# A change to a kernel

A Trainium2 kernel in raw Bass. Each change is traced through the code before it is run; then its result is given, and at the end why.

## The inputs

From the reference program:

~~~python
D_MODEL = 1024
BATCH = 1
SEQ = 256
DEPTH = 1
HEAD_DIM = 128
N_HEADS_MOBA = 8
N_HEADS_GDN = 8
MOBA_WIDTH = N_HEADS_MOBA * HEAD_DIM
GDN_WIDTH = N_HEADS_GDN * HEAD_DIM
MOBA_BLOCK = 256
MOBA_TOPK = 3
MOBA_Q_CHUNK = 32
GDN_CHUNK = 64
CONV_WIDTH = 4
ROPE_THETA = 10000.0
D_FF = -(-8 * D_MODEL // (3 * 256)) * 256
PLE_DIM = 256
EPS = 1e-6
IN_SIZES = (MOBA_WIDTH, MOBA_WIDTH, MOBA_WIDTH, 3 * GDN_WIDTH, GDN_WIDTH,
            N_HEADS_GDN, N_HEADS_GDN, D_MODEL, D_MODEL)
IN_SPLITS = tuple(int(s) for s in np.cumsum(IN_SIZES)[:-1])
IN_WIDTH = int(sum(IN_SIZES))
MEM_LEN = 256
DA_HEADS = 4
DA_QK_DIM = 64
DA_V_DIM = 2 * DA_QK_DIM
DA_WIDTH = DA_HEADS * DA_V_DIM
QK_WIDTH = DA_HEADS * 2 * DA_QK_DIM
POOL_WINDOWS = (2, 4, 8, 16)
POOL_GROUPS = len(POOL_WINDOWS)
POOL_WIDTH = D_MODEL - DA_WIDTH
POOL_GROUP_DIM = POOL_WIDTH // POOL_GROUPS
MIX_WIDTH = DA_WIDTH + POOL_WIDTH
IN_WIDTH_2 = 2 * QK_WIDTH + DA_WIDTH + POOL_WIDTH
ROPE_THETA_2 = 500000.0
def setup_inputs(seed=0):
    out = dict(first_inputs(seed))
    for name, value in second_inputs(seed + 1).items():
        if name != "x":
            out[name + "_2"] = value
    return out
def setup_inputs(seed=0):
    import zlib
    import numpy as np
    out = dict(_drawn_inputs(seed))
    spreads = {}
    factors = {'g_mix_pre_2': 4.329,
     'lambda_q1_2': 8.0,
     'lambda_k1_2': 4.389,
     'lambda_q2_2': 3.741,
     'lambda_k2_2': 2.784,
     'g_subln_2': 8.0,
     'g_mix_post_2': 5.521,
     'g_x_pre_2': 6.352,
     'g_mem_2': 4.304,
     'g_x_post_2': 19.439,
     'g_ffn_pre_2': 12.866,
     'g_ffn_post_2': 31.523}
    for name, (base, spread) in spreads.items():
        noise = np.random.default_rng([zlib.crc32(name.encode()), seed]).standard_normal(out[name].shape)
        drawn = base * np.exp(spread * noise) if base else spread * noise
        out[name] = __import__('jax').numpy.asarray(drawn.astype(out[name].dtype))
    for name, factor in factors.items():
        out[name] = (out[name] * factor).astype(out[name].dtype)
    return out
~~~

## The kernel

This version passes the check below. Parts that the changes do not touch are left out, as marked.

~~~python
from contextlib import ExitStack
import numpy as np
import concourse.bass as bass
from concourse import mybir
F32 = mybir.dt.float32
F32R = mybir.dt.float32r
I32 = mybir.dt.int32
ALU = mybir.AluOpType
ACT = mybir.ActivationFunctionType
AX = mybir.AxisListType
P = 128
SEQ = 256
NT = SEQ // P
D = 1024
KD = D // P
HD = 128
GH = 4
FF = 2816
KF = FF // P
# ... lines 20 to 28 left out
UNIT = 1024
# ... lines 30 to 39 left out
def constant_tables():
    i = np.arange(P)
    row, col = i[:, None], i[None, :]
# ... lines 43 to 68 left out
    def mark(self, *name):
        self.n += 1
        if name:
            self.names[name] = self.n
        return self.sem, 1
    def __call__(self, *name):
        return self.sem, (self.known[name] if self.known else 1)
def schedule():
# ... lines 77 to 90 left out
    s += [("xq",), ("cross",), ("xo",), ("norm", "x"), ("next", "x")]
    s += [("ffn", 2, c) for c in range(6)] + [("down", 2), ("norm", "ffn2")]
    return s
FILLING = {("decay", 0): [("moba", 0, 0)], ("tok", 0): [("moba", 0, 1)], ("feat", 0): [("moba", 0, 2)],
           ("att", 0): [("z", 0)], ("inv", 0): [("z", 1), ("ga", 0)],
           ("decay", 1): [("moba", 1, 0)], ("tok", 1): [("moba", 1, 1)], ("feat", 1): [("moba", 1, 2)],
# ... lines 97 to 103 stand in the diff
            ("cross",): [(("xkv", 3), 0, 4)]}
HEAD = 6
TAIL = 5
INPUT = {("proj_b",): ("yb",), ("w_out",): ("merge",), ("ffn", 1, 0): ("next", "mix"), ("ple_gate",): ("next", "ffn1"),
         ("in2", 0): ("next", "ple"), ("xq",): ("next", "mix2"), ("xo",): ("cross",), ("ffn", 2, 0): ("next", "x")}
SCHEDULE = schedule()
def weight_units(w):
    def columns(m, c0, n=512):
        per = UNIT // n
# ... lines 113 to 117 left out
    def of(step):
# ... lines 119 to 129 left out
        if kind == "ffn":
            n = 512 if step[2] < FF // 512 else FF % 512
            gate, up = ("w_ffn_gate", "w_ffn_up") if step[1] == 1 else ("w_gate_2", "w_up_2")
# ... lines 133 to 139 left out
    for step in SCHEDULE:
        if step in EMBEDDED:
# ... lines 142 to 147 left out
def build(nc, a, out, known):
# ... lines 149 to 151 left out
    UNITS = weight_units(w)
    FIRST, LAST = {}, {}
    NUMBER = {}
    for n, (step, j, _) in enumerate(UNITS):
        FIRST.setdefault(step, n)
        LAST[step] = n
        NUMBER[step, j] = n
# ... lines 159 to 162 left out
    SLOT, BEFORE = [], []
# ... lines 164 to 172 left out
    FREED = [next((n for n in range(len(UNITS)) if BEFORE[n] > u), len(UNITS)) for u in range(len(UNITS))]
    ENTRY = {n: o for o in (SCAN, GATE, OUT) for n in [next(n for n in range(OPENED[o], len(UNITS)) if SLOT[n] >= SPLIT)]}
    ctx = ExitStack()
    with ctx:
# ... lines 177 to 180 left out
        def place(name, shape, dt=F32, offset=None):
            size = 4 * int(np.prod(shape[1:]))
            if offset is None:
                offset = at[0]
                at[0] += -(-size // 32) * 32
            return nc.alloc_sbuf_tensor_at(name, list(shape), dt, offset=offset)
# ... lines 187 to 196 stand in the diff
        yL = place("yL", [P, KD, SEQ], F32R)
        B = at[0]
        hH = place("hH", [P, KF, SEQ], F32R, Y)
        hL = place("hL", [P, KF, SEQ], F32R, Y + KF * SEQ * 4)
        def big(name, kb, shape, dt=F32):
            return place(name, shape, dt, B + int(kb * KB))
# ... lines 203 to 227 left out
        S = big("S", 72, [P, GH, HD])
# ... lines 229 to 233 left out
        sil = big("sil", 36, [P, NT, 512])
        hm = big("hm", 40, [P, NT, 512])
# ... lines 236 to 239 left out
        mem = big("mem", 60, [P, NT, D])
        xkT = big("xkT", 68, [P, KD, SEQ])
        lnm = big("lnm", 68, [P, KD])
        lnp = big("lnp", 72, [P, D])
        xv = big("xv", 76, [P, NT, D])
# ... lines 245 to 250 stand in the diff
        qk2 = big("qk2", 8, [P, NT, 2, 2 * GH, 64])
        v2 = big("v2", 16, [P, NT, GH, HD])
        u2 = big("u2", 20, [P, NT, 512])
# ... lines 254 to 275 left out
        ident, tri, ones = square(0), square(1), square(2)
# ... lines 277 to 282 left out
            at_ = base_t + 2 * NT * HD + ROPE2 + n * HALF
            return table[:, at_:at_ + HALF]
# ... lines 285 to 291 stand in the diff
        def each(ap, n):
            return ap.unsqueeze(1).to_broadcast([ap.shape[0], n, ap.shape[1]])
        ss = tiny(8)
        rv = tiny(16)
        rt = tiny(16)
        rstd0 = tiny(2)
        rstd_m = tiny(2)
        rstd_p = tiny(2)
        rstd_h = tiny(2)
# ... lines 301 to 315 left out
        rq2, kinv, kbr, vshare, less = tiny(8), tiny(8), tiny(8), tiny(8), tiny(4)
        warmth, rates0 = tiny(1), tiny(1)
        mx, nm, rs, ri = tiny(16), tiny(16), tiny(16), tiny(16)
        lam = tiny(4)
        posf = tiny(2)
        ang, kk, sn, cs = tiny(16), tiny(16), tiny(16), tiny(16)
# ... lines 322 to 327 stand in the diff
        pos_i = big("pos_i", 58, [P, NT], I32)
        psr = place("psr", [4, P], F32, Y + 12 * KB + 512)
        r2t = [place(f"r2t{n}", [P, 4 * GH * ROPE2], F32, Y + 10 * KB + 512 * n) for n in range(4)]
        L = [ctx.enter_context(nc.psum_tensor(f"L{n}", [P, 512], F32)) for n in range(4)]
        Q = [ctx.enter_context(nc.psum_tensor(f"Q{n}", [P, 512], F32)) for n in range(4)]
        diff_banks = [[Q[0], Q[1], Q[2]], [Q[3], L[0], L[2]]]
        tensor_done, scalar_done, vector_done = sem("tensor_done"), sem("scalar_done"), sem("vector_done")
        w_landed = [sem(f"w_landed{n}") for n in range(RAW)]
        last_gained = sem("last_gained")
        w_hi_there, w_lo_there, w_used = sem("w_hi_there"), sem("w_lo_there"), sem("w_used")
        PE = Done(tensor_done, known.get("pe"))
        AC = Done(scalar_done, known.get("act"))
        VE = Done(vector_done, known.get("dve"))
# ... lines 341 to 343 left out
        landed = {n: sem(f"{n}_landed") for n in load_names}
        stored = sem("stored")
        def fed(step, units=None):
            return w_used, (LAST[step] if units is None else NUMBER[step, units - 1]) + 1
# ... lines 348 to 350 left out
        def row(ap, n):
            return ap.rearrange("(o d) -> o d", o=1).to_broadcast([P, n])
# ... lines 353 to 358 stand in the diff
            pair = Q[2:4] if (gr, part) == (0, 1) else L[2 * (part % 2):2 * (part % 2) + 2]
            return pair[ct // 2][:, (ct % 2) * SEQ:(ct % 2 + 1) * SEQ]
        @block.sync
        def _(sp):
            for t in range(NT):
                sp.dma_start(x0[:, t, :], a["x"][0][t * P:(t + 1) * P, :]).then_inc(landed[f"x{t}"], 16)
            for n, (step, _, src) in enumerate(UNITS):
                if n >= RAW:
                    sp.wait_ge(w_lo_there, n - RAW + 1)
                dst = raw[:, n % RAW, :].rearrange("p (k n) -> p k n", k=src.shape[1])
                sp.dma_start(dst, src).then_inc(w_landed[n % RAW], 16)
                if n == RAW - 1:
                    sp.dma_start(ba_raw.rearrange("p (k n) -> p k n", k=KD),
                                 w["w_in"][:, COL["ba"]:COL["ba"] + 16].rearrange("(k p) n -> p k n", p=P)).then_inc(landed["ba"], 16)
                    sp.dma_start(dtb, row(a["dt_bias"][0], 8)).then_inc(landed["dtb"], 16)
                    sp.dma_start(alog, row(a["a_log"][0], 8)).then_inc(landed["alog"], 16)
                    sp.dma_start(gnorm, row(a["gdn_norm"][0], HD)).then_inc(landed["gnorm"], 16)
# ... lines 376 to 382 left out
        def _(pool):
            for n in range(len(UNITS)):
                pool.wait_ge(w_hi_there, n + 1)
                for half in range(2):
                    cc = slice(half * UNIT // 2, (half + 1) * UNIT // 2)
                    hi, lo = halves[SLOT[n]]
# ... lines 389 to 394 left out
        def _(pe):
            mm, turn = nc.tensor.matmul, nc.tensor.transpose
# ... lines 397 to 400 left out
            def unit(n, k):
                hi, lo = halves[SLOT[n]]
                return hi.rearrange("p (k n) -> p k n", k=k), lo.rearrange("p (k n) -> p k n", k=k)
            def column_unit(step, j, banks, n=512, sH=uH, sL=uL, tiles=range(NT), ks=None, used=1):
                n0 = NUMBER[step, j]
                per = UNIT // n
                ks = range(per) if ks is None else ks
                if 0 in tiles and 0 in ks:
                    pe.wait_ge(w_lo_there, n0 + 1)
                wH, wL = unit(n0, per)
                k_tiles, k0 = KD, (j % (KD // per)) * per
                if len(tiles) == 2:
                    for i in ks:
                        k = k0 + i
                        for t in tiles:
                            last = split_mm(banks[t][:, 0:n], sH[:, k, t * P:(t + 1) * P], sL[:, k, t * P:(t + 1) * P],
                                            wH[:, i, :], wL[:, i, :], k == 0, k == k_tiles - 1)
                else:
                    t = tiles[0]
                    for i in range(per):
                        k = k0 + i
                        last = split_mm(banks[t][:, 0:n], sH[:, k, t * P:(t + 1) * P], sL[:, k, t * P:(t + 1) * P],
                                        wH[:, i, :], wL[:, i, :], k == 0, k == k_tiles - 1)
                if 1 in tiles and per - 1 in ks:
                    if used:
                        last.then_inc(w_used, used)
                elif 1 not in tiles and k == k_tiles - 1:
                    last.then_inc(*PE.mark(step, "first tile"))
            def row_piece(step, j, t, c, sH, sL, k_tiles):
                n0 = NUMBER[step, j]
                if t == 0 and c == 0:
                    pe.wait_ge(w_lo_there, n0 + 1)
                wH, wL = unit(n0, 2)
# ... lines 434 to 510 left out
            def skewed_columns(first, second, first_banks, second_banks):
# ... lines 512 to 528 left out
                column_unit(first[0], first[1] + 1, first_banks, tiles=(1,))
                bank_free(source, 1, 1)
                for j in range(2):
                    column_unit(second[0], second[1] + j, second_banks, tiles=(1,), used=0)
                wait_low(source, 1, 1)
# ... lines 534 to 539 stand in the diff
                      ("moba", 0, 1): ([L[0], L[1]], [VE(("conv", 0, 2), "taps done")]),
                      ("moba", 1, 1): ([L[0], L[1]], [VE(("conv", 1, 2), "taps done")]),
                      ("moba", 0, 2): ([L[2], L[3]], [VE(("moba", 0, 0), "rope", 1)]),
# ... lines 543 to 550 left out
            def fill(step, i, ks=None):
                n = FIRST[FILLING[step][0]] + i
                f, j = next((f, n - FIRST[f]) for f in FILLING[step] if FIRST[f] <= n <= LAST[f])
                banks, free_ = inside[f]
# ... lines 555 to 592 left out
            def embed():
                pe.wait_ge(*VE(("p",), "lo"))
                for k in range(2):
                    n = NUMBER[("ple",), k]
                    pe.wait_ge(w_lo_there, n + 1)
                    wH, wL = unit(n, 2)
# ... lines 599 to 612 left out
            def keys(step, banks, between=None):
                for pair in range(2):
                    if pair and between:
                        between()
                    for k in range(KD):
                        n0 = NUMBER[step, k // 2]
                        if pair == 0 and k % 2 == 0:
                            pe.wait_ge(w_lo_there, n0 + 1)
                        wH, wL = unit(n0, 2)
# ... lines 622 to 679 left out
            def conv(gr, part, inside_=None):
                step = ("conv", gr, part)
                n0 = FIRST[step]
# ... lines 683 to 760 left out
            for step in SCHEDULE:
# ... lines 762 to 885 left out
                elif kind == "inv":
# ... lines 887 to 889 left out
                    def place(bank, d, t, pair):
                        c0 = (2 * t + pair) * HALF
                        return bank[d, c0:c0 + HALF]
# ... lines 893 to 982 left out
                        keys(step, [L[0], L[2]], last_probs)
                elif kind == "ffn":
# ... lines 985 to 1029 stand in the diff
                    else:
                        for c in range(2):
                            for j in range(KF - TAIL, KF):
                                row_piece(step, j, 1, c, hH, hL, KF)
                elif kind == "in2":
# ... lines 1035 to 1037 left out
                    elif c == 3:
# ... lines 1039 to 1042 left out
                        pe.wait_ge(landed["psc"], 16)
                        turn(Q[3][:, 0:4], psr[:, :], ident[0:4, 0:4]).then_inc(*PE.mark(("pool",), "scale"))
                        heads2(0)
                    elif c == 2:
                        pe.wait_ge(*AC(("in2", 1), 1))
                        pe.wait_ge(*VE(("in2", 1), "rope", 1))
                        for j in range(4):
                            if j == 2:
                                pe.wait_ge(*VE(("pool",), "scale"))
                                heads2(1)
                            column_unit(step, j, [L[1], L[3]])
                        pe.wait_ge(landed["poolm"], 16)
# ... lines 1055 to 1062 left out
                elif kind == "diff":
                    pe.wait_ge(*AC(("heads2",), "heads", 3))
                    banks = diff_banks
# ... lines 1066 to 1124 left out
        def _(act):
            made = [0]
            copy, actf = nc.scalar.copy, nc.scalar.activation
            def split_up_to(n):
                while made[0] < min(n, len(UNITS)):
                    u = made[0]
                    act.wait_ge(w_landed[u % RAW], 16 * (u // RAW + 1))
                    if BEFORE[u] >= 0:
                        act.wait_ge(w_used, BEFORE[u] + 1)
                    opened = ENTRY.get(u)
                    if opened == SCAN:
                        act.wait_ge(*PE(("scan", 1), "o", 1))
                        act.wait_ge(*VE(("scan", 1), "sum", 1))
                    elif opened == GATE:
                        act.wait_ge(*VE(("e",), "e", 3))
                    elif opened == OUT:
                        act.wait_ge(*VE(("dnorm",), "da", 2 * GH - 1))
                    copy(halves[SLOT[u]][0], raw[:, u % RAW, :]).then_inc(w_hi_there, 1)
                    made[0] += 1
# ... lines 1144 to 1152 left out
            def split_freed(step, j):
                split_up_to(FREED[NUMBER[step, j]])
# ... lines 1155 to 1164 left out
            def heads2(part):
                dst = dkT if part else dqT
                for pair in range(2):
                    b = 2 * part + pair
                    act.wait_ge(*PE(("heads2",), "turned", b))
                    actf(dst[:, 2 * pair:2 * pair + 2, :], Q[b][:].rearrange("p (h d) -> p h d", h=2), ACT.Copy,
                         scale=1.0 if part else 0.125).then_inc(*AC.mark(("heads2",), "heads", b))
            def cross_heads(t):
                act.wait_ge(*PE(("cross",), "turned", t, 1))
                actf(cqT[:, 4:8, t * P:(t + 1) * P], Q[1][:].rearrange("p (k n) -> p k n", k=4), ACT.Copy, scale=1.0 / 16).then_inc(*AC.mark(("cross",), "heads", t))
            def cross_exp(t):
                for i in range(GH):
                    n_ = t * GH + i
                    act.wait_ge(*VE(("cross",), "max", t, i // 2))
                    actf(cp[:, t, i, :], L[2 * t + i // 2][:, (i % 2) * SEQ:(i % 2 + 1) * SEQ], ACT.Exp,
                         bias=nm[:, n_:n_ + 1], accum_out=rs[:, n_:n_ + 1]).then_inc(*AC.mark(("cross",), "exp", t, i))
            def cross_probs(t):
                for j in range(2):
                    act.wait_ge(*PE(("cross",), "probs turned", t, j))
                    copy(cpT[:, j, :, t * P:(t + 1) * P], Q[2 * t + j][:].rearrange("p (h d) -> p h d", h=GH)).then_inc(*AC.mark(("cross",), "probs", t, j))
            def cross_hi(t):
                for c in range(2):
                    act.wait_ge(*PE(("cross",), "out", t, c))
                    copy(uH[:, 4 * c:4 * c + 4, t * P:(t + 1) * P], Q[2 * t + c][:].rearrange("p (h d) -> p h d", h=4)).then_inc(*AC.mark(("cross",), "hi", t, c))
            def kept(what, t, c):
                act.wait_ge(*VE(("norm", what), "next", t, c))
                copy(h[:, t, c * 512:(c + 1) * 512], L[2 * t + c][:]).then_inc(*AC.mark(("norm", what), "kept", t, c))
            def square_sum(what, t):
                act.wait_ge(*AC(("norm", what), "kept", t, 1))
                actf(tmp[:, t, :], h[:, t, :], ACT.Square, accum_out=ss[:, 4 + t:5 + t]).then_inc(*AC.mark(("next", what), "hss", t))
            def row_sum(what, b):
                t, c = b // 2, b % 2
                src_step = SOURCE[what]
                act.wait_ge(*(PE(src_step, "bank", b) if b < 3 else fed(src_step)))
                cc = slice(c * 512, (c + 1) * 512)
                if what == "ple":
# ... lines 1201 to 1206 stand in the diff
                actf(cv, cv, ACT.Silu).then_inc(*AC.mark(("conv", gr, part), "silu"))
            def load(name, dst, src, *waits, **how):
                for wt in waits:
                    act.wait_ge(*wt)
                act.dma_start(dst, src, **how).then_inc(landed[name], 16)
            def parameters(what):
                done = VE(("norm", what), "next", 1, 1)
                if what == "mix":
                    load("gA_ffn1", gA[:], row(a["ln_post_ffn"][0], D), done)
                    load("p", pt[:], tokens(a["p"][0, 0]))
                    load("lnp", lnp[:], row(a["ln_ple"][0], D))
                    load("pos", pos_i[:], a["positions_2"][0].rearrange("(t p) -> p t", p=P), allow_slow_non_contiguous=True)
                    for n, v_ in enumerate(("lambda_q1_2", "lambda_k1_2", "lambda_q2_2", "lambda_k2_2")):
                        act.dma_start(lamv[:, n, :], row(a[v_], 64)).then_inc(landed["lamv"], 16)
                if what == "ffn1":
                    load("gB_ple", gB[:], row(a["g_mix_pre_2"], D), done)
                    load("gA_mix2", gA[:], row(a["g_mix_post_2"], D))
                if what == "ple":
                    load("gB_mix2", gB[:], row(a["g_x_pre_2"], D), done)
                    load("psc", psr[:], a["pool_scale_2"].rearrange("(g c) -> g c", c=P))
                    load("wpool", wpool[:], a["w_pool_2"].rearrange("g c d -> c g d"))
                    load("gsub", gsub[:], row(a["g_subln_2"], HD))
                    load("poolm", poolm[:].rearrange("p a b c -> p (a b c)"), a["pool_table"])
                if what == "mix2":
                    load("gA_x", gA[:], row(a["g_x_post_2"], D), done)
                    load("gB_x", gB[:], row(a["g_ffn_pre_2"], D))
                if what == "x":
                    load("gA_ffn2", gA[:], row(a["g_ffn_post_2"], D), done)
# ... lines 1235 to 1239 left out
            consumed = 0
            for step in SCHEDULE:
                kind = step[0]
                if step in LAST:
                    consumed = max(consumed, LAST[step] + 1)
# ... lines 1245 to 1317 left out
                elif kind == "moba":
                    _, gr, part = step
# ... lines 1320 to 1329 left out
                elif kind == "att":
                    gr = step[1]
                    outs = [qTa[:, 0:2, :], qTa[:, 2:4, :], kTa[:, 0:2, :], kTa[:, 2:4, :]]
                    for b in range(4):
                        act.wait_ge(*PE(step, "turned", b))
                        actf(outs[b], Q[b][:].rearrange("p (h d) -> p h d", h=2), ACT.Copy,
                             scale=float(HD) ** -0.5 if b < 2 else 1.0).then_inc(*AC.mark(step, "heads", b))
# ... lines 1337 to 1354 left out
                elif kind in ("z", "ga", "gb"):
# ... lines 1356 to 1359 left out
                    banks = {"z": ((0, 1), (2, 3)), "ga": ((0, 1), (0, 1)), "gb": ((2, 3), (0, 1))}[kind][c]
# ... lines 1361 to 1363 left out
                elif kind == "inv":
# ... lines 1365 to 1375 left out
                    for odd, of in enumerate(diagonal):
                        turned = Q[2][of, :].rearrange("p (n b d) -> p n b d", n=NT * 2, b=2)
# ... lines 1378 to 1381 left out
                elif kind == "scan":
# ... lines 1383 to 1387 left out
                    for t in range(NT):
                        act.wait_ge(*PE(step, "o", t))
                        ot = Q[t][:].rearrange("p (h d) -> p h d", h=GH)
                        actf(sq[t][:], ot, ACT.Square).then_inc(*AC.mark(step, "sq", t))
# ... lines 1392 to 1405 left out
                elif kind == "merge":
# ... lines 1407 to 1409 left out
                    split_freed(("proj_b",), 7)
# ... lines 1411 to 1413 left out
                elif kind in ("w_out", "ple_gate"):
                    split_freed(step, KD - TAIL - 1)
# ... lines 1416 to 1422 stand in the diff
                        act.wait_ge(landed["lnm"], 16)
                        for j in range(4):
                            act.wait_ge(*PE(("mem",), "turned", j))
                            for i in range(2):
                                k = 2 * j + i
                                last = actf(mH[:, k, :], Q[j][:, i * SEQ:(i + 1) * SEQ], ACT.Copy, scale=lnm[:, k:k + 1])
                            last.then_inc(*AC.mark(("mem",), "hi", j))
                        split_past(step, 5)
                        act.wait_ge(*PE(("p",), "turned"))
                        copy(pH[:], Q[3][:].rearrange("p (k n) -> p k n", k=2)).then_inc(*AC.mark(("p",), "hi"))
                        split_past(step, 8)
                        act.wait_ge(*fed(("ple",)))
                        for b in range(4):
                            actf(xv[:, b // 2, b % 2 * 512:(b % 2 + 1) * 512], Q[b][:], ACT.Square, scale=D ** -0.5,
                                 accum_out=ss_p[:, b:b + 1]).then_inc(*AC.mark(("e",), "ss", b))
# ... lines 1438 to 1485 left out
                        square_sum(what, 1)
                elif kind == "ffn":
# ... lines 1488 to 1522 stand in the diff
                    def projected(t):
                        src = L[(0, 1, 1, 0)[c] + 2 * t][:]
# ... lines 1525 to 1530 left out
                        actf(dst, src, ACT.Copy, scale=rstd_h[:, t:t + 1]).then_inc(*AC.mark(step, t))
                    if c == 0:
                        split_past(step, 1)
                        for t in range(NT):
                            act.wait_ge(*VE(("next", "ple"), "rstd", t))
# ... lines 1536 to 1538 left out
                            if t == 0:
                                act.wait_ge(*PE(step, "first tile"))
                                projected(0)
                                split_past(step, 3)
                        act.wait_ge(*fed(step))
# ... lines 1544 to 1638 left out
        def _(dve):
            V = nc.vector
            def v(ins, *name):
                ins.then_inc(*VE.mark(*name))
                dve.wait_ge(vector_done, VE.n)
# ... lines 1644 to 1648 left out
            def tt(out_, x_, y_, op, *name):
                v(V.tensor_tensor(out_, x_, y_, op), *name)
# ... lines 1651 to 1655 left out
            def stt(out_, x_, s_, y_, op0, op1, *name):
                v(V.scalar_tensor_tensor(out=out_, in0=x_, scalar=s_, in1=y_, op0=op0, op1=op1), *name)
# ... lines 1658 to 1684 left out
            def heads(bank, n=GH):
                return bank[:].rearrange("p (h d) -> p h d", h=n)
# ... lines 1687 to 1700 left out
            def gained(what, b):
                c = b % 2
                dve.wait_ge(*AC(("norm", what), "ss", b))
                v(V.tensor_tensor(L[b][:], L[b][:], gA[:, c * 512:(c + 1) * 512], ALU.mult))
            def root(what, t):
                if RES[what][0]:
                    dve.wait_ge(*AC(("norm", what), "ss", 2 * t + 1))
                    ts(rv[:, t:t + 1], ss[:, 2 * t:2 * t + 1], ss[:, 2 * t + 1:2 * t + 2], EPS, ALU.add, ALU.add)
                    rsqrt_one(rstd_o[:, t:t + 1], rv[:, t:t + 1])
            def added(what, t, half):
# ... lines 1711 to 1718 left out
                else:
                    dve.wait_ge(*AC(step, "gate", t, half))
                    v(V.tensor_tensor(L[b][:], L[b][:], e[:, t, cc], ALU.mult))
                    v(V.tensor_tensor(to, L[b][:], h[:, t, cc], ALU.add), *name)
            def scaled(what, t, half):
# ... lines 1724 to 1729 stand in the diff
                    ts(rv[:, t:t + 1], ss[:, 4 + t:5 + t], 1.0 / D, EPS, ALU.mult, ALU.add)
                    rsqrt_one(rstd_h[:, t:t + 1], rv[:, t:t + 1], ("next", what), "rstd", t)
            def roped(step, t):
                _, gr, part = step
                if t == 0:
                    dve.wait_ge(*fed(step))
                    if gr == 1 and part == 0:
                        dve.wait_ge(*PE(("att", 0), "turned", 3))
# ... lines 1738 to 1760 left out
            for step in SCHEDULE:
# ... lines 1762 to 1775 left out
                        vector_next(V.tensor_scalar(xn0[:, 1, cc], x0[:, 1, cc], rstd0[:, 1:2], None, ALU.mult), step, "scaled", 1, j)
# ... lines 1777 to 1783 left out
                                vector_next(V.tensor_scalar(uH[:, k, :], Q[j][:, i * SEQ:(i + 1) * SEQ], gain0[:, k:k + 1], None, ALU.mult), step, "hi", k)
# ... lines 1785 to 1794 left out
                    v(V.tensor_copy(baT[0:16, :], Q[0][0:16, 0:SEQ]), step, "turned")
# ... lines 1796 to 1804 left out
                elif kind == "conv":
                    _, gr, part = step
# ... lines 1807 to 1857 left out
                elif kind == "moba":
                    _, gr, part = step
# ... lines 1860 to 1888 left out
                elif kind == "att":
# ... lines 1890 to 1912 left out
                    for b in range(2):
                        dve.wait_ge(*AC(step, "hi", b))
                        k0 = gr * GH + 2 * b
# ... lines 1916 to 2022 left out
                elif kind == "next":
# ... lines 2024 to 2040 left out
                    else:
                        added(what, 1, 1)
                        scaled(what, 1, 1)
                        lo_half(step, 1, 0)
                    lo_half(step, 1, 1)
                    row_root(what, 0)
                    row_root(what, 1)
# ... lines 2048 to 2074 stand in the diff
                            dve.wait_ge(*AC(("mem",), "hi", j))
                            for i in range(2):
                                k = 2 * j + i
                                stt(mL[:, k, :], Q[j][:, i * SEQ:(i + 1) * SEQ], lnm[:, k:k + 1], mH[:, k, :].bitcast(F32),
                                    ALU.mult, ALU.subtract, *((("mem",), "lo", j) if i else ()))
                        dve.wait_ge(*AC(("p",), "hi"))
                        tt(pL[:], heads(Q[3], 2), pH[:].bitcast(F32), ALU.subtract, ("p",), "lo")
                        dve.wait_ge(landed["lnp"], 16)
                        for t in range(NT):
                            dve.wait_ge(*AC(("e",), "ss", 2 * t + 1))
# ... lines 2085 to 2089 left out
                        dve.wait_ge(landed["pos"], 16)
# ... lines 2091 to 2109 left out
                elif kind == "in2":
# ... lines 2111 to 2114 left out
                    for t in range(NT):
# ... lines 2116 to 2118 left out
                        c_, s_ = each(cs3[:, t, :], 2 * GH), each(sn3[:, t, :], 2 * GH)
# ... lines 2120 to 2200 left out
def kernel(**inputs):
# ... lines 2202 to 2210 left out
    _, known = program({})
    nc, _ = program(known)
    r = run_bass_kernel_spmd(nc, [arrays], core_ids=[0])
    return r.results[0]["out"]
~~~

## The check

Each version is built for the chip and then run in the instruction-level simulator with its race detector on. The run must end, and the outputs must be finite and agree with the reference within bounds. A version can fail by a data race, a semaphore race, a deadlock, NaN or inf, wrong values, a read of memory that it has not written, or a refusal by the build. The simulator fills memory that was never written with NaN and refuses most reads of bytes that still belong to an earlier tile. The race detector takes semaphore waits and drains, with what follows from them, as order. Queue order serves between TensorE's matmuls and transposes, except in the row-tile case below; on another engine it does not order a compute instruction's write after an earlier compute instruction's read, whatever the distance. It also counts as data races, when nothing orders them, two engines on one PSUM bank and 32-partition quadrant, reads included; two matmuls from different row tiles of one tiling mode into one bank and quadrant; and two Pool instructions in which different Q7 cores both read or both write the same 16 partitions, the cores being counted from each operand's start partition. A wait on an engine's compute instruction covers its earlier compute instructions. Most reads of SBUF or PSUM bytes last written under another tensor's name are refused, padding included.

## Change 1, to the kernel above

~~~diff
--- before.py
+++ after.py
@@ -97,7 +97,9 @@
            ("att", 1): [("ga", 1)], ("inv", 1): [("gb", 0), ("gb", 1)],
            ("yb",): [("proj_a",)]}
 INSIDE = {f for fs in FILLING.values() for f in fs}
-ROW_ORDER = {("out2",): (4, 5, 6, 7, 0, 1, 2, 3)}
+ROW_ORDER = {("out2",): (4, 5, 6, 7, 0, 1, 2, 3),
+             ("down", 1): (*range(4, FF // P), 0, 1, 2, 3),
+             ("down", 2): (*range(4, FF // P), 0, 1, 2, 3)}
 EMBEDDED = {("down", 1): [(("down", 1), 0, 9), (("ple",), 0, 2), (("down", 1), 9, 22)],
             ("dnorm",): [(("xkv", 2), 0, 4), (("out2",), 0, 4)],
             ("out2",): [(("out2",), 4, 8)],
@@ -187,10 +189,10 @@
         raw = place("raw", [P, RAW, UNIT])
         w_hi = place("w_hi", [P, SPLIT, UNIT], F32R)
         w_lo = place("w_lo", [P, SPLIT, UNIT], F32R)
-        uH = place("uH", [P, KD, SEQ], F32R)
-        uL = place("uL", [P, KD, SEQ], F32R)
+        uu = place("uu", [P, 2, KD, SEQ], F32R)
+        uH, uL = uu[:, 0], uu[:, 1]
         table = place("table", [P, 5 * P + 2 * NT * HD + ROPE2 + LEVELS * HALF])
-        small = place("small", [P, 960])
+        small = place("small", [P, 960 + SEQ])
         at[0] += (base - at[0]) % SPAN
         Y = at[0]
         yH = place("yH", [P, KD, SEQ], F32R)
@@ -245,6 +247,7 @@
         mH = big("mH", 84, [P, KD, SEQ], F32R)
         mL = big("mL", 92, [P, KD, SEQ], F32R)
         pt = big("pt", 52, [P, NT, PLE])
+        small_part = big("small_part", 54, [P, 4, SEQ])
         pH = big("pH", 54, [P, PLE // P, SEQ], F32R)
         pL = big("pL", 56, [P, PLE // P, SEQ], F32R)
         poolm = big("poolm", 0, [P, 4, NT, SEQ])
@@ -285,7 +288,7 @@
         free = [0]
         def tiny(n):
             free[0] += n
-            assert free[0] <= 960
+            assert free[0] <= 960 + SEQ
             return small[:, free[0] - n:free[0]]
         def over(ap, n):
             return ap.unsqueeze(2).to_broadcast([P, ap.shape[1], n])
@@ -322,6 +325,7 @@
         snr, csr = kk, ang
         psc = tiny(4)
         r1, floor = tiny(8), tiny(8)
+        row_h = tiny(SEQ)
         baH = big("baH", 36, [P, KD, 16], F32R)
         baL = big("baL", 37, [P, KD, 16], F32R)
         baT = big("baT", 64, [P, SEQ])
@@ -353,6 +357,11 @@
         SOURCE = {"mix": ("w_out",), "ffn1": ("down", 1), "ple": ("ple_gate",), "mix2": ("out2",), "x": ("xo",), "ffn2": ("down", 2)}
         RES = {"mix": ("ln_post_mix", "ln_pre_ffn"), "ffn1": ("ln_post_ffn", None), "ple": (None, "g_mix_pre_2"),
                "mix2": ("g_mix_post_2", "g_x_pre_2"), "x": ("g_x_post_2", "g_ffn_pre_2"), "ffn2": ("g_ffn_post_2", None)}
+        gates = Q
+        def ups(c):
+            return L if c < 5 else Q[2:4]
+        def hidden_part(f):
+            return sil[:, f // 2, (f % 2) * SEQ:(f % 2 + 1) * SEQ]
         def conv_bank(gr, part, ct):
             if (gr, part) == (0, 0):
                 return L[ct][:, 0:SEQ]
@@ -534,6 +543,11 @@
                 column_unit(first[0], first[1] + 2, first_banks, tiles=(1,))
                 column_unit(first[0], first[1] + 3, first_banks, tiles=(1,), used=3)
                 for j in range(2, 4):
+                    if j == 3 and first[0][0] == "ffn":
+                        for t in range(NT):
+                            pe.wait_ge(*VE(source, "rstd", t))
+                            last = mm(Q[0][:, t * P:(t + 1) * P], rstd_h[:, t:t + 1].to_broadcast([P, P]), ident, start=True, stop=True)
+                        last.then_inc(*PE.mark(first[0], "row"))
                     column_unit(second[0], second[1] + j, second_banks)
             inside = {("moba", 0, 0): ([L[2], L[3]], [VE(("conv", 0, 1), "taps done")]),
                       ("moba", 1, 0): ([L[2], L[3]], [VE(("conv", 1, 1), "taps done")]),
@@ -985,45 +999,62 @@
                     _, blk, c = step
                     n = 512 if c < 5 else 256
                     half = (LAST[step] + 1 - FIRST[step]) // 2
-                    if c > 1:
-                        pe.wait_ge(*AC(("ffn", blk, c - 1), "silu", 1))
                     if c == 0:
                         skewed_columns((step, 0), (step, half), [L[0], L[2]], [L[1], L[3]])
                         continue
-                    for j in range(half):
-                        column_unit(step, j, [Q[0], Q[1]] if c == 1 else [L[0], L[2]], n)
-                    if c > 0:
-                        prev = ("ffn", blk, c - 1)
-                        pe.wait_ge(*VE(prev, "hidden", 1))
-                        for j in range(2):
-                            for i in range(2):
-                                for t in range(NT):
-                                    last = turn(Q[2 * (c % 2) + j][:, i * SEQ + t * P:i * SEQ + (t + 1) * P],
-                                                hm[:, t, (2 * j + i) * P:(2 * j + i + 1) * P], ident)
-                            last.then_inc(*PE.mark(prev, "turned", j))
-                    for j in range(half, 2 * half):
-                        column_unit(step, j, [L[1], L[3]] if c < 5 else [Q[1], Q[0]], n)
+                    prev = ("ffn", blk, c - 1)
+                    per = UNIT // n
+                    for j in range(2 * half):
+                        n0 = NUMBER[step, j]
+                        pe.wait_ge(w_lo_there, n0 + 1)
+                        wH, wL = unit(n0, per)
+                        banks = gates if j < half else ups(c)
+                        for i in range(per):
+                            k = (j % half) * per + i
+                            for f in range(n // P):
+                                if k == 0:
+                                    if j == 0 and c == 1:
+                                        pe.wait_ge(*VE(prev, "row"))
+                                    elif j == 0:
+                                        pe.wait_ge(*AC(prev, "silu", f))
+                                    elif c == 1:
+                                        pe.wait_ge(*VE(prev, "hidden", 1))
+                                    elif c == 5:
+                                        pe.wait_ge(*AC(prev, "silu", 2 + f))
+                                    else:
+                                        pe.wait_ge(*VE(prev, "lo", f))
+                                feature = slice(f * P, (f + 1) * P)
+                                if k < KD - 1:
+                                    mm(banks[f][:].rearrange("p (a n) -> p a n", a=2), wH[:, i, feature], uu[:, :, k, :], start=k == 0, stop=False)
+                                    last = mm(banks[f][:, 0:SEQ], wL[:, i, feature], uH[:, k, :], start=False, stop=False)
+                                else:
+                                    mm(banks[f][:, 0:SEQ], wL[:, i, feature], uH[:, k, :], start=False, stop=False)
+                                    last = mm(banks[f][:].rearrange("p (a n) -> p a n", a=2), wH[:, i, feature], uu[:, :, k, :], start=False, stop=True)
+                        last.then_inc(w_used, 1)
                 elif kind == "down":
                     blk = step[1]
-                    prev = ("ffn", blk, 5)
-                    pe.wait_ge(*AC(prev, "silu", 1))
-                    free_ = [VE(("ffn", blk, 4), "hidden", t) for t in range(NT) for _ in range(2)]
+                    prev = ("ffn", blk, 0)
+                    free_ = [VE(("ffn", blk, 4), "lo", b) for b in range(4)]
                     for k in range(KF - TAIL):
                         if k == 1:
-                            pe.wait_ge(*VE(prev, "hidden", 1))
-                            for i in range(2):
-                                for t in range(NT):
-                                    last = turn(Q[0][:, i * SEQ + t * P:i * SEQ + (t + 1) * P], hm[:, t, i * P:(i + 1) * P], ident)
-                            last.then_inc(*PE.mark(prev, "turned", 0))
-                        elif k == 3 and blk == 1:
-                            pe.wait_ge(*VE(prev, "lo", 0))
+                            pe.wait_ge(*AC(("ffn", blk, 5), "silu", 1))
+                            for j in range(2):
+                                for i in range(2):
+                                    for t in range(NT):
+                                        last = turn(Q[j][:, i * SEQ + t * P:i * SEQ + (t + 1) * P],
+                                                    hm[:, t, (2 * j + i) * P:(2 * j + i + 1) * P], ident)
+                                last.then_inc(*PE.mark(prev, "turned", j))
+                        elif k == 4 and blk == 1:
+                            pe.wait_ge(*VE(prev, "lo", 1))
+                            pe.wait_ge(*VE(("ffn", blk, 5), "lo", 1))
                             turn_tiles(("mem",), mem, range(4), lambda j, t: AC(("mem",), "scaled", t))
                         elif k == 6 and blk == 1:
                             turn_embedding()
                         elif k == 9 and blk == 1:
                             embed()
                         row_unit(step, k, hH, hL, KF, free_ if k == 0 else None)
-                    pe.wait_ge(*VE(prev, "lo", 0))
+                    pe.wait_ge(*VE(prev, "lo", 1))
+                    pe.wait_ge(*VE(("ffn", blk, 5), "lo", 1))
                     row_tail(step, hH, hL, KF, KF - TAIL, 0)
                     if blk == 1:
                         row_tail(step, hH, hL, KF, KF - TAIL, 1, following(step))
@@ -1201,6 +1232,13 @@
                     actf(L[b][:], L[b][:], ACT.Sigmoid).then_inc(*AC.mark(("norm", what), "gate", t, c))
                 else:
                     actf(hg[:, t, cc], L[b][:], ACT.Square, scale=D ** -0.5, accum_out=ss[:, b:b + 1]).then_inc(*AC.mark(("norm", what), "ss", b))
+            def up_parts(step, count):
+                act.wait_ge(*fed(step))
+                for f in range(count):
+                    copy(small_part[:, f, :], ups(step[2])[f][:, SEQ:]).then_inc(*AC.mark(step, "up part", f))
+            def hidden_high(step, f):
+                act.wait_ge(*VE(step, "hidden", f))
+                copy(hH[:, 4 * step[2] + f, :], ups(step[2])[f][:, 0:SEQ]).then_inc(*AC.mark(step, "hi", f))
             def silu(gr, part):
                 act.wait_ge(*VE(("conv", gr, part), "taps done"))
                 cv = C[:, part * GH:(part + 1) * GH, :]
@@ -1416,7 +1454,15 @@
                     if kind == "ple_gate":
                         parameters("ffn1")
                 elif kind == "down":
-                    prev = ("ffn", step[1], 5)
+                    blk = step[1]
+                    up_parts(("ffn", blk, 5), 2)
+                    for f in range(2):
+                        hidden_high(("ffn", blk, 5), f)
+                    split_up_to(FREED[FIRST[step] - 1])
+                    for j in range(2):
+                        prev = ("ffn", blk, 0)
+                        act.wait_ge(*PE(prev, "turned", j))
+                        copy(hH[:, 2 * j:2 * j + 2, :], Q[j][:].rearrange("p (k n) -> p k n", k=2)).then_inc(*AC.mark(prev, "hi", j))
                     if step[1] == 1:
                         split_past(step, 2)
                         act.wait_ge(w_used, CLOSED[SCAN] + 1)
@@ -1488,35 +1534,39 @@
                     _, blk, c = step
                     n = 512 if c < 5 else 256
                     half = (LAST[step] + 1 - FIRST[step]) // 2
+                    if c == 0:
+                        split_up_to(FREED[FIRST[step] + half - 1] - 1)
+                        act.wait_ge(*fed(step, half))
+                        act.wait_ge(*VE(("next", "mix" if blk == 1 else "x"), "rstd", 1))
+                        for t in range(NT):
+                            actf(sil[:, t, :], L[2 * t][:], ACT.Silu, scale=rstd_h[:, t:t + 1]).then_inc(*AC.mark(step, "silu", t))
+                        split_freed(step, 2 * half - 2)
+                        parameters("mix" if blk == 1 else "x")
+                        split_up_to(FREED[consumed - 1] - 1)
+                        continue
+                    if c > 1:
+                        up_parts(("ffn", blk, c - 1), 4)
+                    for f in range(4 if c > 1 else 0):
+                        hidden_high(("ffn", blk, c - 1), f)
+                        if f < half:
+                            split_up_to(FREED[FIRST[step] + f] - (f == half - 1))
                     split_up_to(FREED[FIRST[step] + half - 1] - 1)
                     act.wait_ge(*fed(step, half))
-                    if c > 0:
-                        act.wait_ge(*VE(("ffn", blk, c - 1), "hidden", 1))
-                    else:
-                        act.wait_ge(*VE(("next", "mix" if blk == 1 else "x"), "rstd", 1))
-                    for t in range(NT):
-                        gate = Q[t] if c == 1 else L[2 * t]
-                        actf(sil[:, t, 0:n], gate[:, 0:n], ACT.Silu, scale=rstd_h[:, t:t + 1]).then_inc(*AC.mark(step, "silu", t))
-                    if c == 0:
-                        split_freed(step, 2 * half - 2)
-                        parameters("mix" if blk == 1 else "x")
-                    todo = ([c - 1] if c > 0 else []) + ([5] if c == 5 else [])
-                    for c_ in todo:
-                        prev = ("ffn", blk, c_)
-                        if c_ == 5:
-                            split_up_to(FREED[FIRST[("down", blk)] - 1])
-                        elif (blk, c) == (1, 1):
-                            act.wait_ge(landed["mem"], 16)
-                            for t in range(NT):
-                                actf(xv[:, t, :], mem[:, t, :], ACT.Square, accum_out=ss[:, 4 + t:5 + t]).then_inc(*AC.mark(("mem",), "ss", t))
-                        elif (blk, c) == (1, 3):
-                            for t in range(NT):
-                                act.wait_ge(*VE(("mem",), "rstd", t))
-                                actf(mem[:, t, :], mem[:, t, :], ACT.Copy, scale=rstd_m[:, t:t + 1]).then_inc(*AC.mark(("mem",), "scaled", t))
-                        for j in range(2 if c_ < 5 else 1):
-                            act.wait_ge(*PE(prev, "turned", j))
-                            bank = Q[2 * ((c_ + 1) % 2) + j]
-                            copy(hH[:, 4 * c_ + 2 * j:4 * c_ + 2 * j + 2, :], bank[:].rearrange("p (k n) -> p k n", k=2)).then_inc(*AC.mark(prev, "hi", j))
+                    for f in range(n // P):
+                        copy(small_part[:, f, :], gates[f][:, SEQ:]).then_inc(*AC.mark(step, "gate part", f))
+                    for f in range(n // P):
+                        act.wait_ge(*VE(step, "gate", f))
+                        actf(hidden_part(f), gates[f][:, 0:SEQ], ACT.Silu).then_inc(*AC.mark(step, "silu", f))
+                        if f == 1:
+                            split_up_to(FREED[FIRST[step] + half])
+                    if (blk, c) == (1, 1):
+                        act.wait_ge(landed["mem"], 16)
+                        for t in range(NT):
+                            actf(xv[:, t, :], mem[:, t, :], ACT.Square, accum_out=ss[:, 4 + t:5 + t]).then_inc(*AC.mark(("mem",), "ss", t))
+                    elif (blk, c) == (1, 3):
+                        for t in range(NT):
+                            act.wait_ge(*VE(("mem",), "rstd", t))
+                            actf(mem[:, t, :], mem[:, t, :], ACT.Copy, scale=rstd_m[:, t:t + 1]).then_inc(*AC.mark(("mem",), "scaled", t))
                     split_up_to(FREED[consumed - 1] - 1)
                 elif kind == "in2":
                     c = step[1]
@@ -1724,6 +1774,23 @@
                 if RES[what][1]:
                     b, cc = 2 * t + half, slice(half * 512, (half + 1) * 512)
                     v(V.tensor_tensor(hg[:, t, cc], L[b][:], gB[:, cc], ALU.mult), ("norm", what), "next", t, half)
+            def summed(bank, f, *name):
+                tt(bank[:, 0:SEQ], bank[:, 0:SEQ], small_part[:, f, :], ALU.add)
+                tt(bank[:, 0:SEQ], bank[:, 0:SEQ], row_h, ALU.mult, *name)
+            def hidden_out(step, count):
+                banks = ups(step[2])
+                def low(f):
+                    dve.wait_ge(*AC(step, "hi", f))
+                    k = 4 * step[2] + f
+                    tt(hL[:, k, :], banks[f][:, 0:SEQ], hH[:, k, :].bitcast(F32), ALU.subtract, step, "lo", f)
+                for f in range(count):
+                    dve.wait_ge(*AC(step, "up part", f))
+                    summed(banks[f], f)
+                    dve.wait_ge(*AC(step, "silu", f))
+                    tt(banks[f][:, 0:SEQ], banks[f][:, 0:SEQ], hidden_part(f), ALU.mult, step, "hidden", f)
+                    if f:
+                        low(f - 1)
+                low(count - 1)
             def row_root(what, t):
                 if RES[what][1]:
                     dve.wait_ge(*AC(("next", what), "hss", t))
@@ -2048,27 +2115,30 @@
                 elif kind == "ffn":
                     _, blk, c = step
                     n = 512 if c < 5 else 256
-                    def low(c_, j):
-                        prev = ("ffn", blk, c_)
-                        dve.wait_ge(*AC(prev, "hi", j))
-                        k0 = 4 * c_ + 2 * j
-                        tt(hL[:, k0:k0 + 2, :], heads(Q[2 * ((c_ + 1) % 2) + j], 2), hH[:, k0:k0 + 2, :].bitcast(F32), ALU.subtract, prev, "lo", j)
-                    if c > 0:
-                        low(c - 1, 0)
-                        low(c - 1, 1)
+                    if c > 1:
+                        hidden_out(("ffn", blk, c - 1), 4)
                     if (blk, c) == (1, 2):
                         for t in range(NT):
                             dve.wait_ge(*AC(("mem",), "ss", t))
                             ts(rv[:, t:t + 1], ss[:, 4 + t:5 + t], 1.0 / D, EPS, ALU.mult, ALU.add)
                             rsqrt_one(rstd_m[:, t:t + 1], rv[:, t:t + 1], ("mem",), "rstd", t)
-                    dve.wait_ge(*fed(step))
-                    for t in range(NT):
-                        dve.wait_ge(*AC(step, "silu", t))
-                        up = L[2 * t + 1][:, 0:n] if c < 5 else Q[1 - t][:, 0:n]
-                        stt(hm[:, t, 0:n], up, rstd_h[:, t:t + 1], sil[:, t, 0:n], ALU.mult, ALU.mult, step, "hidden", t)
-                    if c == 5:
-                        low(5, 0)
+                    if c == 0:
+                        dve.wait_ge(*PE(step, "row"))
+                        v(V.tensor_copy(row_h, Q[0][:, 0:SEQ]), step, "row")
+                        dve.wait_ge(*fed(step))
+                        for t in range(NT):
+                            dve.wait_ge(*AC(step, "silu", t))
+                            stt(hm[:, t, :], L[2 * t + 1][:], rstd_h[:, t:t + 1], sil[:, t, :], ALU.mult, ALU.mult, step, "hidden", t)
+                        continue
+                    for f in range(n // P):
+                        dve.wait_ge(*AC(step, "gate part", f))
+                        summed(gates[f], f, step, "gate", f)
                 elif kind == "down":
+                    hidden_out(("ffn", step[1], 5), 2)
+                    for j in range(2):
+                        prev = ("ffn", step[1], 0)
+                        dve.wait_ge(*AC(prev, "hi", j))
+                        tt(hL[:, 2 * j:2 * j + 2, :], heads(Q[j], 2), hH[:, 2 * j:2 * j + 2, :].bitcast(F32), ALU.subtract, prev, "lo", j)
                     if step[1] == 1:
                         dve.wait_ge(landed["lnm"], 16)
                         for j in range(4):
~~~

### Trace

1. Hunks in order.
   - `ROW_ORDER` gains both `down` steps: tiles 4..21, then 0..3.
   - `uH`/`uL` become views of one `uu`. `small` grows by 256 columns (1 KiB), with `row_h` carved from it.
   - `small_part` is 4 KiB at B+54 KB, over `pH`/`pL`.
   - Helpers `gates = Q`, `ups(c)`, `hidden_part` are added.
   - PE: a `row` matmul into Q[0]; ffn c>=1 computes features on partitions; `down` turns chunk 0 into Q[0], Q[1].
   - ACT: `up_parts`, `hidden_high`, new ffn and down branches.
   - DVE: `summed`, `hidden_out`, new ffn and down branches.

2. `uu`. Size is 2*8*256*4 = 16 KiB, equal to the two old tensors. `uu[:, :, k, :]` is [128, 2, 256], a 512-column moving operand, and its bytes are written through views of the same tensor, so the name agrees. `small` grows by 1 KiB; the pad `(base - at[0]) % SPAN` depends on left-out constants, so no total can be formed.

3. `small_part` spans 54..58 KB; `pt` (2*256*4 = 2 KiB) ends at 54 and `pos_i` starts at 58. Could a `pH` write land under a pending read? `pH` is written after `PE(("p",), "turned")`, which PE issues at k == 6, past its k == 4 wait on `VE(("ffn", blk, 5), "lo", 1)`. That DVE instruction follows every `small_part` read of block 1. Closed.

4. The `row` matmul: `rstd_h` broadcast as stationary times `ident` gives rstd[n] on every output partition, so `row_h` holds the token scale along the free axis. Does Q[0] still have readers? PE waits `VE(source, "rstd", t)`; on DVE `row_root` comes after `lo_half(step, 1, 1)`, and lo follows hi. Two `start=True` groups in Q[0] use disjoint columns; by the Trainium skill's PSUM page the second clears bits, not the first's data. c == 1 waits `VE(prev, "row")` before writing Q. Closed.

5. Accumulation for c>=1. At k=0 the first matmul covers all 512 columns with start; wL*uH then adds into columns 0..255. At k=7 the full-width matmul comes last with stop. The halves hold wH*uH + wL*uH and wH*uL, which `summed` adds and scales. Units: n=512 gives per=2, half=4; c=5 gives per=4, half=2, so k runs 0..7 in both, one `w_used` each. Correct.

6. Banks.
   - Gates: PE c>1 waits `AC(prev, "silu", f)`, the last reader of Q[f].
   - Ups: c=1 waits `hidden` 1, which reads L[3] after the silus; c=2..4 wait `lo` f, the last read of L[f]; c=5 uses Q[2], Q[3] after silu 2+f.
   - ACT copies `[SEQ:]` before DVE's `summed` of that bank, through `up part` and `gate part`. `hi` follows `hidden`, and `lo` follows `hi`. Neighbouring f values are different banks.
   No collision on these lines.

7. `small_part` and `sil` reuse. Gate parts of c are written after `hidden_high` waited on all four `hidden` of c-1, which follow their `summed`. `up_parts` of c come after ACT waited on every `gate` of c. `hidden_part(f)` is rewritten after `VE(step, "gate", f)`, which DVE issues after `hidden_out` of c-1. Closed.

8. Waiting cycles? PE's gates in c need the silus of c-1, already ahead in ACT's queue. ACT's split inside the `hidden_high` loop waits for gate unit FIRST+f of c, which PE reaches without any `lo` of c-1. DVE's `hidden_out(c-1)` needs `fed(c-1)` only. In `down`, the split to FREED[FIRST-1] needs only the last ffn unit. No cycle shows; the number of slots is left out.

9. `down`, positions to tiles. KF = 22, TAIL = 5, so the main loop is k = 0..16 and the tail positions 17..21. Under the new order position 0 is tile 4, position 12 is tile 16, position 15 is tile 19, position 16 is tile 20, position 17 is tile 21, and 18..21 are tiles 0..3. The bodies that index by `ROW_ORDER` are left out, but `out2` already takes this route.

10. Tiles 4..19 come from c=1..4. `free_` at k=0 waits the four `lo` of c=4, covering their hH and hL. Tile 20 is `4*5 + 0`, from c=5, f=0: hH by `hidden_high(("ffn", blk, 5), 0)`, hL by `low(0)` in `hidden_out`. What holds PE at position 16?

11. Block 1: `elif k == 4 and blk == 1` waits `VE(prev, "lo", 1)` and `VE(("ffn", blk, 5), "lo", 1)`, ahead of k=16. Covered.

12. Block 2: that branch is skipped. The wait on `VE(("ffn", blk, 5), "lo", 1)` stands after the loop, before `row_tail`; k=16 is inside the loop. The waits before it are `lo` 0..3 of c=4, `AC(("ffn", blk, 5), "silu", 1)` at k=1, and `w_lo_there` per unit. Silu 1 follows `gate` 1 on DVE, which is earlier than `hidden_out(5)`.

13. Can `w_lo_there` carry the order? If ACT splits the unit for position 16 after `hidden_high`, hH tile 20 is covered. ACT's newest DVE wait there is `VE(step, "hidden", 1)`. In `hidden_out` with count 2, DVE issues hidden 0, then `summed` and hidden 1, then `if f: low(f - 1)`, then low(1). Hidden 1 precedes low(0), so that chain stops one instruction short of the hL tile 20 write. Later ACT copies into `hH` wait only on `PE(prev, "turned", j)`, and the copies of `split_up_to` in this `down` on `w_landed` and `w_used`; the printed Pool wait is on `w_hi_there`. No printed line orders PE's read of `hL[:, 20, :]` after DVE's write.

14. In the old order position 16 was tile 16, from c=4, and tiles 20 and 21 lay in the tail behind the wait; the reorder moved tile 20 one position before it. The Trainium skill's overview says engines run independently and order only through semaphores, so the likely lateness of k=16 is not an order.

15. Remaining operands: `summed`, `hidden` and `low` each have one PSUM and one SBUF input and 4-byte outputs, legal by the PSUM page. `hm` in `down` is the c=0 data, no longer overwritten by later chunks.

16. Weighing: the values, banks and reuse trace through. The fault met is in the second `down`: a TensorE read of hL tile 20 unordered with the DVE subtract that writes it. A detector that goes by semaphores should report it unless left-out lines add a wait. The forecast is a data race.

Verdict before the run: it fails with a data race (chance of passing: 17 in 100).

### Result

The version failed with a data race.

~~~text
RaceCondition: Single-core race (core 0)
READ(hL_58) without proper synchronization with prior op WRITE(hL_58) which is DVE instruction #1015, but this READ is only synchronized with DVE instructions through #1014.
Prior Instruction I-11738 : DVE TensorTensor wait:S[scalar_done]>=418 out=[dt.float32r@hL_58_set+5120:[[5632, 128], [1, 256]]] in=[dt.float32@Q2_set:[[512, 128], [1, 256]], dt.float32@hH_57_set+5120:[[5632, 128], [1, 256]]] op=AluOpType.subtract  update:S[vector_done]++1
Current Instruction I-7471 :  PE Matmult out=[dt.float32@L0_set:[[512, 128], [1, 512]]] in=[dt.float32r@w_hi_50_set+1024:[[6144, 128], [1, 512]], dt.float32r@hL_58_set+5120:[[5632, 128], [1, 128]]] start_tensor_calc=False stop_tensor_calc=False tile_size=(128, 128) tile_position=(0, 0) 
~~~

## Trying a fix

Steps 12 and 13 found it: hL offset 5120 is tile 20, DVE #1015 is `low(0)` of chunk 5 reading Q2, and #1014 is hidden 1. Position 16 needs `lo` 0 inside the loop. Tile 21 and tiles 0..3 stay behind the later waits.

~~~diff
--- before.py
+++ after.py
@@ -1053,4 +1053,6 @@
                         elif k == 9 and blk == 1:
                             embed()
+                        elif k == KF - TAIL - 1:
+                            pe.wait_ge(*VE(("ffn", blk, 5), "lo", 0))
                         row_unit(step, k, hH, hL, KF, free_ if k == 0 else None)
                     pe.wait_ge(*VE(prev, "lo", 1))
~~~

At k = 16 PE now waits for the subtract that writes hL tile 20; that subtract waits for ACT's hH copy, so both operands are ordered. The wait needs only `fed` of chunk 5 and work already issued, so no cycle appears. In block 1 it repeats an order already held. No space or count changes. The remaining risk is a fault hidden behind this race, in the norm after `down` or in the output values. Chance of passing: 85 in 100.

The patched version passed the check.

The pass confirms that the added wait orders the read of hL tile 20 after its subtract, on top of steps 12 and 13; the patched version was not run on a chip. The patch cures the fault. It keeps the new tile order and both later waits. In the forecast's "needs only `fed` of chunk 5 and work already issued", the work already issued includes ACT's, since the chain also waits on `AC(step, "up part", f)`, `AC(step, "silu", f)` and `AC(step, "hi", f)`.

## Why change 1 failed

The deciding rule, in the Trainium skill's architecture overview, is that engines order only through semaphores and unsynced access is a real hazard. A chip could therefore read stale hL. Not run there. Before the change, tiles 20 and 21 were consumed in the tail, behind a wait on chunk 5's last hL write, so the loop needed none of its own.

The trace in hindsight. Steps 9 to 13 decided it: the position map, the guard that block 2 skips, and DVE's order of hidden 1 before `low(0)`.

Step 8 is false twice. "DVE's `hidden_out(c-1)` needs `fed(c-1)` only" is wrong: it waits on `AC(step, "up part", f)`, `AC(step, "silu", f)` and `AC(step, "hi", f)`. "needs only the last ffn unit" is wrong: `split_up_to` also waits on `w_landed`, and on further semaphores for units in `ENTRY`.

The patched version differs only in one added wait, which settles the doubts over cycles, banks and reuse in the simulator. The bodies of `row_unit` and `row_tail` were left out, so step 9 relied on `out2`.

To carry over. When a change reorders the tiles a loop consumes, map each position to its producer again and check, for each value of a guard such as `blk == 1`, that some wait, direct or through a chain of semaphores, orders the last write of that tile before the trip that reads it.
